# A change to a kernel

A Trainium2 kernel in Tile. Each change is traced through the code before it is run; then its result is given, and at the end why.

## The inputs

From the reference program:

~~~python
D_MODEL = 2048
BATCH = 1
SEQ = 256
DEPTH = 1
CHUNK = 64
Q_BLOCK = 128
D_CONV = D_MODEL // 2
CONV_GROUPS = 8
CONV_K = 3
QK_NOPE = 128
QK_ROPE = 64
V_HEAD = 128
MLA_HEADS = (D_MODEL // 2) // V_HEAD
D_ATTN_OUT = MLA_HEADS * V_HEAD
Q_LORA = D_MODEL // 4
KV_LORA = D_MODEL // 4
ROPE_THETA = 10000.0
D_MIX = D_CONV + D_ATTN_OUT
IN_SPLIT_SIZES = (D_CONV, D_CONV, D_CONV, Q_LORA, KV_LORA, QK_ROPE)
IN_COLS = sum(IN_SPLIT_SIZES)
PEER_HEADS = 8
PEER_N_KEYS = 128
PEER_N_EXPERTS = PEER_N_KEYS * PEER_N_KEYS
PEER_QDIM = 256
PEER_TOPK = 16
PEER_TOKEN_BLOCK = 128
N_MOD = 6
EPS = 1e-6
NEG_INF = -1e30
kernel_name = 'hybrid_conv_mla_peer_adaln_block'
_drawn_inputs = setup_inputs
def setup_inputs(seed: int = 0) -> dict:
    key = jax.random.key(seed)
    ks = jax.random.split(key, 20)
    f32 = jnp.float32
    nrm = lambda k, shape, s: jax.random.normal(k, shape, f32) * s
    gain = lambda k, shape: 1.0 + 0.02 * jax.random.normal(k, shape, f32)
    L = DEPTH
    return {
        'x': jax.random.normal(ks[0], (BATCH, SEQ, D_MODEL), f32),
        'c': jax.random.normal(ks[1], (BATCH, D_MODEL), f32),
        'w_ada': nrm(ks[2], (L, D_MODEL, N_MOD * D_MODEL), 0.5 * D_MODEL ** -0.5),
        'b_ada': nrm(ks[3], (L, N_MOD * D_MODEL), 0.02),
        'g_norm_mix': gain(ks[4], (L, D_MODEL)),
        'w_in': nrm(ks[5], (L, D_MODEL, IN_COLS), D_MODEL ** -0.5),
        'conv_w': nrm(ks[6], (L, CONV_K, D_CONV), CONV_K ** -0.5),
        'g_q_lat': gain(ks[7], (L, Q_LORA)),
        'w_uq': nrm(ks[8], (L, Q_LORA, MLA_HEADS * (QK_NOPE + QK_ROPE)), Q_LORA ** -0.5),
        'g_kv_lat': gain(ks[9], (L, KV_LORA)),
        'w_ukv': nrm(ks[10], (L, KV_LORA, MLA_HEADS * (QK_NOPE + V_HEAD)), KV_LORA ** -0.5),
        'g_out_conv': gain(ks[11], (L, D_CONV)),
        'g_out_attn': gain(ks[12], (L, D_ATTN_OUT)),
        'w_out': nrm(ks[13], (L, D_MIX, D_MODEL), D_MIX ** -0.5),
        'g_norm_ffn': gain(ks[14], (L, D_MODEL)),
        'peer_w_q': nrm(ks[15], (L, D_MODEL, PEER_HEADS * PEER_QDIM), D_MODEL ** -0.5),
        'peer_sub_keys': nrm(ks[16], (L, PEER_HEADS, 2, PEER_N_KEYS, PEER_QDIM // 2), (PEER_QDIM // 2) ** -0.5),
        'peer_u': nrm(ks[17], (L, PEER_N_EXPERTS, D_MODEL), D_MODEL ** -0.5),
        'peer_v': nrm(ks[18], (L, PEER_N_EXPERTS, D_MODEL), PEER_HEADS ** -0.5),
        'g_final': gain(ks[19], (D_MODEL,)),
    }
def setup_inputs(seed=0):
    import zlib
    import numpy as np
    out = dict(_drawn_inputs(seed))
    spreads = {}
    factors = {'g_norm_mix': 6.227,
     'g_q_lat': 8.0,
     'g_kv_lat': 8.0,
     'g_out_conv': 53.746,
     'g_out_attn': 21.419,
     'g_norm_ffn': 24.758,
     'g_final': 24.733}
    for name, (base, spread) in spreads.items():
        noise = np.random.default_rng([zlib.crc32(name.encode()), seed]).standard_normal(out[name].shape)
        drawn = base * np.exp(spread * noise) if base else spread * noise
        out[name] = __import__('jax').numpy.asarray(drawn.astype(out[name].dtype))
    for name, factor in factors.items():
        out[name] = (out[name] * factor).astype(out[name].dtype)
    return out
~~~

## The kernel

This version passes the check below. Parts that the changes do not touch are left out, as marked.

~~~python
from contextlib import ExitStack
import numpy as np
import concourse.bass as bass
import concourse.tile as tile
from concourse import mybir
from concourse._compat import with_exitstack
F32 = mybir.dt.float32
F32R = mybir.dt.float32r
BF = mybir.dt.bfloat16
U32 = mybir.dt.uint32
AF = mybir.ActivationFunctionType
ALU = mybir.AluOpType
AX = mybir.AxisListType
PSUM = bass.MemoryType.PSUM
DRAM = bass.MemoryType.DRAM
D = 2048
T = 256
NC_ = D // 128
EPS = 1e-6
NEG = -1e30
HEADS = 8
PHEADS = 8
TOPK = 16
NBLK = 128
UPART = 64
WRAW = 3
SIDE = 3.4
HP = 100
PACE = 0.86
ABLK = 8
TB = 16
VEC = {}
_off = 0
for _n, _w in (("c", 16), ("b_ada", 80), ("g_norm_mix", 16), ("g_norm_ffn", 16), ("conv_w", 24),
               ("g_q_lat", 4), ("g_kv_lat", 4), ("g_out_conv", 8), ("g_out_attn", 8)):
    VEC[_n] = _off
    _off += _w
NVEC = _off
@with_exitstack
def hybrid_block_kernel(
    ctx: ExitStack,
    tc: tile.TileContext,
    xT: bass.AP,
    vecs: bass.AP,
    w_ada: bass.AP,
    w_in: bass.AP,
    w_uq: bass.AP,
    w_ukv: bass.AP,
    w_out: bass.AP,
    w_q: bass.AP,
    keys: bass.AP,
    peer_u: bass.AP,
    peer_v: bass.AP,
    b_gtf: bass.AP,
    g_final: bass.AP,
    c_rope: bass.AP,
    c_mask: bass.AP,
    c_mats: bass.AP,
    out: bass.AP,
):
    nc = tc.nc
    V, S, PE = nc.vector, nc.scalar, nc.tensor
    cst = ctx.enter_context(tc.tile_pool(name="cst", bufs=1))
    wp = ctx.enter_context(tc.tile_pool(name="wp", bufs=2))
    psp = ctx.enter_context(tc.tile_pool(name="psp", bufs=8, space=PSUM))
    drp = ctx.enter_context(tc.tile_pool(name="drp", bufs=1, space=DRAM))
    gd = drp.tile([T // TB, 128, 128, TB], F32, name="gd")
    xd = drp.tile([2, 128, 2048], F32, name="xd")
    def ps_tile(name):
        return psp.tile([128, 512], F32, tag="ps", name=name)
    vec = cst.tile([128, NVEC], F32, name="vec")
    S.dma_start(vec, vecs)
    mats = cst.tile([128, 2, 128], F32, name="mats")
    S.dma_start(mats, c_mats)
    ident = mats[:, 0]
    perm = mats[:, 1]
    ones = cst.tile([128, 128], F32, name="ones")
    V.memset(ones, 1.0)
    iota = cst.tile([128, 128], F32, name="iota")
    nc.gpsimd.iota(iota, pattern=[[1, 128]], base=0, channel_multiplier=0,
                   allow_small_or_imprecise_dtypes=True)
    modc = cst.tile([128, 5, 16], F32, name="modc")
    cact = cst.tile([128, 16], F32, name="cact")
    def vcol(name, i):
        o = VEC[name] + i
        return vec[:, o:o + 1]
    def load_raw(src, name):
        raw = wp.tile([128, 2048], F32, tag="wraw", name=name, bufs=WRAW)
        nc.sync.dma_start(raw, src)
        return raw
    def load_split(src, name):
        raw = load_raw(src, "r" + name)
        hi = wp.tile([128, 2048], F32R, tag="whi", name="h" + name)
        S.activation(hi, raw, AF.Copy)
        lo = wp.tile([128, 2048], F32R, tag="wlo", name="l" + name)
        V.tensor_tensor(lo, raw, hi.bitcast(F32), ALU.subtract)
        return hi, lo
    def split_to(src, hi, lo):
        S.activation(hi, src, AF.Copy)
        V.tensor_tensor(lo, src, hi.bitcast(F32), ALU.subtract)
    def mm3(dst, w, rhs, ncx, woff=0, sets=None):
        whi, wlo = w
        rhi, rlo = rhs
        sets = sets or (tuple(range(ncx)),)
        for cs in sets:
            for c in cs:
                sl = slice((woff + c) * 128, (woff + c + 1) * 128)
                PE.matmul(dst, lhsT=whi[:, sl], rhs=rhi[:, c], start=(c == sets[0][0]), stop=False)
                PE.matmul(dst, lhsT=whi[:, sl], rhs=rlo[:, c], start=False, stop=False)
            for c in cs:
                sl = slice((woff + c) * 128, (woff + c + 1) * 128)
                PE.matmul(dst, lhsT=wlo[:, sl], rhs=rhi[:, c], start=False, stop=(c == sets[-1][-1]))
    def rstd_of(pool, tag, ss, n, shape, name, bufs):
        def mk(k):
            return pool.tile(shape, F32, tag=tag, name=f"{name}{k}", bufs=bufs)
        v = mk("v")
        V.tensor_scalar(v, ss, 1.0 / n, EPS, ALU.mult, ALU.add)
        r = mk("r")
        S.activation(r, v, AF.Sqrt)
        V.reciprocal(r, r)
        V.scalar_tensor_tensor(v, v, -0.5, r, ALU.mult, ALU.mult)
        V.tensor_tensor(v, v, r, ALU.mult)
        V.scalar_tensor_tensor(r, v, 1.5, r, ALU.add, ALU.mult)
        return r
    def ada_acc(acc, m, k):
        raw = load_raw(w_ada[m, k], f"ada{m}_{k}")
        if k == 0:
            V.tensor_scalar(acc, raw, cact[:, 0:1], None, ALU.mult)
        else:
            V.scalar_tensor_tensor(acc, raw, cact[:, k:k + 1], acc, ALU.mult, ALU.add)
    with tc.tile_pool(name="pre", bufs=1) as pre:
        def s2(name):
            return pre.tile([128, 512], F32, tag="s2", name=name, bufs=6)
        def t8(name, dt=F32, shape=(128, 8, 256)):
            return pre.tile(list(shape), dt, tag="t8", name=name, bufs=6)
        xt = pre.tile([128, 16, 256], F32, name="xt")
        for i in range(2):
            S.dma_start(xt[:, 8 * i:8 * i + 8], xT[:, 8 * i:8 * i + 8])
        rope_t = pre.tile([128, 2, 256], F32, name="rope_t")
        mask_t = pre.tile([128, 2, 512], F32, name="mask_t")
        ec = s2("ec")
        S.activation(ec[:, :16], vec[:, :16], AF.Exp, scale=-1.0)
        V.tensor_scalar(ec[:, :16], ec[:, :16], 1.0, None, ALU.add)
        V.reciprocal(ec[:, :16], ec[:, :16])
        V.tensor_tensor(cact, vec[:, :16], ec[:, :16], ALU.mult)
        pending = []
        def spawn(gen):
            pending.append(gen)
            step(gen)
        def step(gen):
            if next(gen, StopIteration) is StopIteration:
                pending.remove(gen)
        def tick():
            for gen in list(pending):
                step(gen)
        def drain():
            while pending:
                tick()
        def ada_finish(m, acc):
            p = ps_tile(f"adaps{m}")
            for j in range(16):
                PE.matmul(p[:, j:j + 1], lhsT=acc[:, j * 128:(j + 1) * 128], rhs=ones[:, 0:1],
                          start=True, stop=True)
            b = VEC["b_ada"] + 16 * m
            V.tensor_tensor(modc[:, m], p[:, :16], vec[:, b:b + 16], ALU.add)
            if m in (1, 4):
                g = VEC["g_norm_mix" if m == 1 else "g_norm_ffn"]
                V.scalar_tensor_tensor(modc[:, m], modc[:, m], 1.0, vec[:, g:g + 16], ALU.add, ALU.mult)
        def ada_stream(ms):
            for m in ms:
                acc = t8(f"acc{m}", shape=(128, 2048))
                for k in range(16):
                    ada_acc(acc, m, k)
                    if k == 15:
                        ada_finish(m, acc)
                    yield
        def small(name, n):
            return pre.tile([128, n], F32, tag="sm", name=name, bufs=6)
        def ss_cols(dst, sq, i):
            for tt in range(2):
                PE.matmul(dst[:, 2 * i + tt:2 * i + tt + 1], lhsT=sq[:, tt * 128:(tt + 1) * 128],
                          rhs=ones[:, 0:1], start=True, stop=True)
        def rstd_cols(ps, k, n, nm):
            v = small(nm + "v", 8)[:, :k]
            V.tensor_scalar(v, ps[:, :k], 1.0 / n, EPS, ALU.mult, ALU.add)
            r = small(nm + "r", 8)[:, :k]
            S.activation(r, v, AF.Sqrt)
            V.reciprocal(r, r)
            V.scalar_tensor_tensor(v, v, -0.5, r, ALU.mult, ALU.mult)
            V.tensor_tensor(v, v, r, ALU.mult)
            V.scalar_tensor_tensor(r, v, 1.5, r, ALU.add, ALU.mult)
            return r
        def rstd_bc(r, cols, nm):
            pb = ps_tile(nm)
            for i, c in enumerate(cols):
                PE.matmul(pb[:, i * 128:(i + 1) * 128], lhsT=r[:, c:c + 1].to_broadcast([128, 128]),
                          rhs=ident, start=True, stop=True)
            return pb
        def htile(name):
            return (cst.tile([128, 16, 256], F32R, tag="hhi", name=name + "hi"),
                    cst.tile([128, 16, 256], F32R, tag="hlo", name=name + "lo"))
        def shift_split(src, shift, hi, lo):
            S.activation(hi, src, AF.Identity, bias=shift)
            V.scalar_tensor_tensor(lo, src, shift, hi.bitcast(F32), ALU.add, ALU.subtract)
        for _ in ada_stream((1,)):
            pass
        sacc = s2("sacc")
        for c in range(16):
            sq = s2(f"xsq{c}")
            S.activation(sq[:, :256], xt[:, c], AF.Square)
            if c == 0:
                V.tensor_copy(sacc[:, :256], sq[:, :256])
            else:
                V.tensor_tensor(sacc[:, :256], sacc[:, :256], sq[:, :256], ALU.add)
        pss = ps_tile("xss")
        ss_cols(pss, sacc, 0)
        r0 = rstd_cols(pss, 2, D, "n0")
        rb0 = rstd_bc(r0, (0, 1), "n0b")
        xs = [t8(f"xs{i}") for i in range(2)]
        for c in range(16):
            V.scalar_tensor_tensor(xs[c // 8][:, c % 8], xt[:, c], modc[:, 1, c:c + 1], rb0[:, :256],
                                   ALU.mult, ALU.mult)
        nc.gpsimd.dma_start(rope_t, c_rope)
        nc.gpsimd.dma_start(mask_t, c_mask)
        for _ in ada_stream((0,)):
            pass
        h = htile("h")
        for c in range(16):
            shift_split(xs[c // 8][:, c % 8], modc[:, 0, c:c + 1], h[0][:, c], h[1][:, c])
        ada = ada_stream((2, 4, 3))
        pace = [0.0]
        def feed(x):
            tick()
            pace[0] += x
            while pace[0] >= 1.0:
                pace[0] -= 1.0
                next(ada, None)
        def proj(src, nt, rhs, nm, sets=None):
            w = load_split(src[nt], f"{nm}{nt}")
            p = ps_tile(f"p{nm}{nt}")
            mm3(p[:, :256], w, rhs, 16, sets=sets)
            feed(PACE)
            return p[:, :256]
        lat = t8("lat")
        lathi = t8("lathi", F32R)
        latlo = t8("latlo", F32R)
        krT = pre.tile([128, 256], F32, name="krT")
        kr2 = pre.tile([128, 2, 256], F32, name="kr2")
        V.memset(kr2, 0.0)
        qrT = pre.tile([128, 4, 256], F32, name="qrT")
        m32 = cst.tile([128, 16, 256], F32, tag="big16", name="m32")
        def lat_chain(which, gname):
            sl = slice(4 * which, 4 * which + 4)
            lsq = s2(f"lsq{which}")
            acc = s2(f"lacc{which}")
            for i in range(2):
                S.activation(lsq.rearrange("p (c t) -> p c t", c=2),
                             lat[:, 4 * which + 2 * i:4 * which + 2 * i + 2], AF.Square)
                if i == 0:
                    V.tensor_tensor(acc[:, :256], lsq[:, :256], lsq[:, 256:], ALU.add)
                else:
                    V.tensor_tensor(acc[:, 256:], lsq[:, :256], lsq[:, 256:], ALU.add)
            V.tensor_tensor(acc[:, :256], acc[:, :256], acc[:, 256:], ALU.add)
            pl = ps_tile(f"ssl{which}")
            ss_cols(pl, acc, 0)
            r = rstd_cols(pl, 2, 512, f"rl{which}")
            yield
            rb = rstd_bc(r, (0, 1), f"rlb{which}")[:, :256]
            for c in range(4):
                i = 4 * which + c
                V.scalar_tensor_tensor(lat[:, i], lat[:, i], vcol(gname, c), rb, ALU.mult, ALU.mult)
            split_to(lat[:, sl], lathi[:, sl], latlo[:, sl])
        def rope(dst, raw, nm, after=None):
            yield
            sw = ps_tile(nm + "sw")
            PE.matmul(sw[:, :256], lhsT=perm, rhs=raw, start=True, stop=True)
            t2 = s2(nm + "t2")
            V.tensor_tensor(t2[:, :256], sw[:, :256], rope_t[:, 1], ALU.mult)
            V.tensor_tensor(dst, raw, rope_t[:, 0], ALU.mult)
            V.tensor_tensor(dst, dst, t2[:, :256], ALU.add)
            if after is not None:
                after()
        def kr_place():
            for i in range(2):
                V.tensor_copy(kr2[64 * i:64 * i + 64, i], krT[64 * i:64 * i + 64])
        def group_norm(g0, ng, nm):
            sg = ps_tile(nm + "ss")
            for i in range(0, ng, 2):
                sq = s2(f"{nm}sq{i}")
                S.activation(sq.rearrange("p (c t) -> p c t", c=2), m32[:, g0 + i:g0 + i + 2], AF.Square)
                for j in range(2):
                    ss_cols(sg, sq[:, j * 256:(j + 1) * 256], i + j)
            r = rstd_cols(sg, 2 * ng, 128, nm)
            yield
            for i in range(0, ng, 2):
                pb = rstd_bc(r, range(2 * i, 2 * i + 4), f"{nm}b{i}")
                for j in range(2):
                    g = g0 + i + j
                    gcol = vcol("g_out_conv", g) if g < 8 else vcol("g_out_attn", g - 8)
                    V.scalar_tensor_tensor(m32[:, g], m32[:, g], gcol, pb[:, j * 256:(j + 1) * 256],
                                           ALU.mult, ALU.mult)
        def conv_group(g):
            nt = 9 + 3 * g
            pc = proj(w_in, nt + 1, h, "win")
            cs = s2(f"cs{g}")
            S.activation(cs[:, :256], pc, AF.Copy)
            ph = proj(w_in, nt + 2, h, "win")
            z = s2(f"z{g}")
            V.memset(z[:, 0:2], 0.0)
            V.tensor_tensor(z[:, 2:258], cs[:, :256], ph, ALU.mult)
            y = m32[:, g]
            V.tensor_scalar(y, z[:, 0:256], vcol("conv_w", g), None, ALU.mult)
            V.scalar_tensor_tensor(y, z[:, 1:257], vcol("conv_w", 8 + g), y, ALU.mult, ALU.add)
            V.scalar_tensor_tensor(y, z[:, 2:258], vcol("conv_w", 16 + g), y, ALU.mult, ALU.add)
            pb = proj(w_in, nt, h, "win")
            V.tensor_tensor(y, y, pb, ALU.mult)
        def uq_tile(j):
            w = load_split(w_uq[j], f"wuq{j}")
            for n2 in range(2):
                p = ps_tile(f"puq{j}_{n2}")
                pv = p.rearrange("p (n t) -> p n t", n=2)
                for i in range(2):
                    mm3(pv[:, i], w, (lathi[:, 0:4], latlo[:, 0:4]), 4, woff=(2 * n2 + i) * 4)
                i0 = 4 * j + 2 * n2
                if i0 < 8:
                    S.activation(qnT[:, i0:i0 + 2], pv, AF.Copy)
                else:
                    raw = s2(f"qraw{i0}")
                    S.activation(raw, p, AF.Copy)
                    for i in range(2):
                        spawn(rope(qrT[:, i0 - 8 + i], raw[:, i * 256:(i + 1) * 256], f"qr{i0 + i}"))
            feed(PACE)
        def uk_tile(j):
            w = load_split(w_ukv[j], f"wuk{j}")
            for n2 in range(2):
                p = ps_tile(f"puk{j}_{n2}")
                pv = p.rearrange("p (n t) -> p n t", n=2)
                for i in range(2):
                    mm3(pv[:, i], w, (lathi[:, 4:8], latlo[:, 4:8]), 4, woff=(2 * n2 + i) * 4)
                i0 = 4 * j + 2 * n2
                S.activation(knT[:, i0:i0 + 2], pv, AF.Copy)
            feed(PACE)
        def uv_tile(j):
            whi, wlo = load_split(w_ukv[2 + j], f"wuv{j}")
            for tt in range(2):
                p = ps_tile(f"puv{j}_{tt}")
                tsl = slice(tt * 128, (tt + 1) * 128)
                for c in range(4):
                    csl = slice(c * 512, (c + 1) * 512)
                    PE.matmul(p, lhsT=lathi[:, 4 + c, tsl], rhs=whi[:, csl], start=(c == 0), stop=False)
                    PE.matmul(p, lhsT=latlo[:, 4 + c, tsl], rhs=whi[:, csl], start=False, stop=False)
                for c in range(4):
                    csl = slice(c * 512, (c + 1) * 512)
                    PE.matmul(p, lhsT=lathi[:, 4 + c, tsl], rhs=wlo[:, csl], start=False, stop=(c == 3))
                S.activation(vt[:, tt, j * 512:(j + 1) * 512], p, AF.Copy)
            feed(PACE)
        ATT_SCALE = float(192 ** -0.5)
        def attend(qt, h0):
            nk = qt + 1
            kv = 128 * nk
            G = 4 // nk
            qs = slice(qt * 128, (qt + 1) * 128)
            nm = f"at{qt}_{h0}"
            p = ps_tile(nm + "s")
            for g in range(G):
                hh = h0 + g
                dst = p[:, g * kv:(g + 1) * kv]
                PE.matmul(dst, lhsT=qnT[:, hh, qs], rhs=knT[:, hh, :kv], start=True, stop=False)
                PE.matmul(dst, lhsT=qrT[:, hh // 2, qs], rhs=kr2[:, hh % 2, :kv],
                          start=False, stop=True)
            s = s2(nm + "sm")
            V.scalar_tensor_tensor(s, p, ATT_SCALE, mask_t[:, qt], ALU.mult, ALU.add)
            st = pre.tile([128, 3, 4], F32, tag="st", name=nm + "st", bufs=3)
            sv = s.rearrange("p (g k) -> p g k", g=G)
            V.tensor_reduce(st[:, 0, :G], sv, AX.X, ALU.max, negate=True)
            for g in range(G):
                S.activation(sv[:, g], sv[:, g], AF.Exp, bias=st[:, 0, g:g + 1],
                             accum_out=st[:, 1, g:g + 1])
            V.reciprocal(st[:, 2, :G], st[:, 1, :G])
            V.tensor_tensor(sv, sv, st[:, 2, :G].unsqueeze(2).to_broadcast([128, G, kv]), ALU.mult)
            yield
            yield
            pt = ps_tile(nm + "pt")
            for i in range(4):
                PE.transpose(pt[:, i * 128:(i + 1) * 128], s[:, i * 128:(i + 1) * 128], ident)
            ptT = s2(nm + "ptT")
            S.activation(ptT, pt, AF.Copy)
            yield
            po = ps_tile(nm + "po")
            for g in range(G):
                hh = h0 + g
                for kt in range(nk):
                    i = g * nk + kt
                    PE.matmul(po[:, g * 128:(g + 1) * 128], lhsT=vt[:, kt, hh * 128:(hh + 1) * 128],
                              rhs=ptT[:, i * 128:(i + 1) * 128], start=(kt == 0), stop=(kt == nk - 1))
            S.activation(m32[:, 8 + h0:8 + h0 + G, qs],
                         po[:, :G * 128].rearrange("p (g t) -> p g t", g=G), AF.Copy)
        for which, gname in ((0, "g_q_lat"), (1, "g_kv_lat")):
            for c in range(4):
                i = 4 * which + c
                p = proj(w_in, i, h, "win")
                S.activation(lat[:, i], p, AF.Copy)
            spawn(lat_chain(which, gname))
        p = proj(w_in, 8, h, "win")
        kraw = s2("kraw")
        S.activation(kraw[:, :256], p, AF.Copy)
        spawn(rope(krT, kraw[:, :256], "kr", kr_place))
        conv_group(0)
        qnT = t8("qnT")
        knT = t8("knT")
        vt = pre.tile([128, 2, 1024], F32, tag="t8", name="vt", bufs=6)
        for j in (2, 0, 1):
            uq_tile(j)
        for j in range(2):
            uk_tile(j)
        for j in range(2):
            uv_tile(j)
        units = {1: (0, 0), 2: (1, 0), 3: (1, 2), 4: (0, 4), 5: (1, 4), 6: (1, 6)}
        for g in range(1, 8):
            if g in units:
                spawn(attend(*units[g]))
            if g == 7:
                spawn(group_norm(4, 2, "cn1"))
            conv_group(g)
            if g == 3:
                spawn(group_norm(0, 4, "cn0"))
            if g == 4:
                spawn(group_norm(8, 4, "an0"))
            if g == 6:
                tick()
                spawn(group_norm(12, 4, "an1"))
        drain()
        mg = htile("mg")
        for c in (0, 2, 8, 10, 12, 14, 4):
            split_to(m32[:, c:c + 2], mg[0][:, c:c + 2], mg[1][:, c:c + 2])
        spawn(group_norm(6, 2, "cn2"))
        sets = ((0, 1, 2, 3, 8, 9, 10, 11, 12, 13, 14, 15, 4, 5), (6, 7))
        xs1 = [t8(f"xs1_{i}") for i in range(2)]
        x1 = cst.tile([128, 2, 2048], F32, tag="big16", name="x1")
        sacc1 = s2("sacc1")
        def wout_evict(dt, p):
            V.scalar_tensor_tensor(xt[:, dt], p, modc[:, 2, dt:dt + 1], xt[:, dt], ALU.mult, ALU.add)
            sq = s2(f"x1sq{dt}")
            S.activation(sq[:, :256], xt[:, dt], AF.Square)
            if dt == 0:
                V.tensor_copy(sacc1[:, :256], sq[:, :256])
            else:
                V.tensor_tensor(sacc1[:, :256], sacc1[:, :256], sq[:, :256], ALU.add)
        def wout_scale(dt):
            V.tensor_scalar(xs1[dt // 8][:, dt % 8], xt[:, dt], modc[:, 4, dt:dt + 1], None, ALU.mult)
        ws = [load_split(w_out[dt], f"wout{dt}") for dt in range(2)]
        pw = [ps_tile(f"pwout{dt}") for dt in range(2)]
        for k in range(2):
            for dt in range(2):
                whi, wlo = ws[dt]
                for c in sets[k]:
                    sl = slice(c * 128, (c + 1) * 128)
                    PE.matmul(pw[dt][:, :256], lhsT=whi[:, sl], rhs=mg[0][:, c],
                              start=(k == 0 and c == sets[0][0]), stop=False)
                    PE.matmul(pw[dt][:, :256], lhsT=whi[:, sl], rhs=mg[1][:, c], start=False, stop=False)
                for c in sets[k]:
                    sl = slice(c * 128, (c + 1) * 128)
                    PE.matmul(pw[dt][:, :256], lhsT=wlo[:, sl], rhs=mg[0][:, c], start=False,
                              stop=(k == 1 and c == sets[1][-1]))
            if k == 0:
                drain()
                split_to(m32[:, 6:8], mg[0][:, 6:8], mg[1][:, 6:8])
                feed(2 * PACE)
        for dt in range(2):
            wout_evict(dt, pw[dt][:, :256])
        for dt in range(2, 16):
            p = proj(w_out, dt, mg, "wout")
            wout_evict(dt, p)
            if dt >= 8:
                wout_scale(2 * (dt - 8))
                wout_scale(2 * (dt - 8) + 1)
        for _ in ada:
            pass
        h2 = htile("h2")
        pss1 = ps_tile("x1ss")
        ss_cols(pss1, sacc1, 0)
        rb1 = rstd_bc(rstd_cols(pss1, 2, D, "n1"), (0, 1), "n1b")
        for c in range(0, 16, 2):
            xv = xs1[c // 8][:, c % 8:c % 8 + 2]
            V.tensor_tensor(xv, xv, rb1[:, :256].unsqueeze(1).to_broadcast([128, 2, 256]), ALU.mult)
            for j in range(2):
                shift_split(xv[:, j], modc[:, 3, c + j:c + j + 1], h2[0][:, c + j], h2[1][:, c + j])
        for tt in range(2):
            for d4 in range(4):
                p = ps_tile(f"x1p{tt}_{d4}")
                for j in range(4):
                    PE.transpose(p[:, j * 128:(j + 1) * 128],
                                 xt[:, 4 * d4 + j, tt * 128:(tt + 1) * 128], ident)
                S.activation(x1[:, tt, d4 * 512:(d4 + 1) * 512], p, AF.Copy)
            S.dma_start(xd[tt], x1[:, tt])
    ap_ = ctx.enter_context(tc.tile_pool(name="ap", bufs=1))
    gp = ctx.enter_context(tc.tile_pool(name="gp", bufs=2))
    sp = ctx.enter_context(tc.tile_pool(name="sp", bufs=1))
    def a8(name, shape=(128, 8, 256)):
        return ap_.tile(list(shape), F32, tag="A", name=name, bufs=UPART // ABLK)
    def g8(name, shape):
        return gp.tile(list(shape), F32, tag="G", name=name)
# ... lines 503 to 511 left out
    def m1(name, dt=F32):
        return sp.tile([128, 256], dt, tag="m1", name=name, bufs=4)
    def e2(name):
        return sp.tile([128, 512], F32, tag="e2", name=name, bufs=4)
    def top16(dv, di, s_, tmp):
        V.max(dv[:, 0:8], s_)
        V.max_index(di[:, 0:8], dv[:, 0:8], s_)
        V.match_replace(tmp, dv[:, 0:8], s_, -3.0e38)
        V.max(dv[:, 8:16], tmp)
        V.max_index(di[:, 8:16], dv[:, 8:16], tmp)
    def key_scores(q4):
        for tt in range(2):
            ps = ps_tile(f"psc{q4}_{tt}")
            for j in range(4):
                hp = 4 * q4 + j
                PE.matmul(ps[:, j * 128:(j + 1) * 128],
                          lhsT=qT[hp // 8][:, hp % 8, tt * 128:(tt + 1) * 128], rhs=keyT[:, hp],
                          start=True, stop=True)
            S.activation(sc[tt][:, 4 * q4:4 * q4 + 4].rearrange("p a b -> p (a b)"), ps, AF.Copy)
    def key_topk(q4):
        for tt in range(2):
            for hp in range(4 * q4, 4 * q4 + 4):
                top16(svs[tt][:, hp], sis[tt][:, hp], sc[tt][:, hp], e2(f"tmp{tt}_{hp}")[:, :128])
    for nt in range(16):
# ... lines 536 to 545 left out
    def oh_make(tt, q):
        ohs = []
        for j in range(2):
            oh = e2(f"oh{tt}_{q}_{j}").rearrange("p (j a i) -> p j a i", j=2, a=2)
            for jj in range(2):
                t = tt * 128 + q * 4 + 2 * j + jj
                V.tensor_scalar(oh[:, jj, 0], iota, i2T[:, t:t + 1], None, ALU.is_equal)
                V.tensor_scalar(oh[:, jj, 1], iota, i1T[:, t:t + 1], gT[:, t:t + 1],
                                ALU.is_equal, ALU.mult)
            ohs.append(oh)
        return ohs
# ... lines 557 to 570 left out
    def side_steps():
# ... lines 572 to 576 left out
        for tt in range(2):
            V.tensor_copy(sifs[tt], sis[tt])
            tk = sp.tile([128, 2048], F32, tag="tk", name=f"tk{tt}")
# ... lines 580 to 631 left out
        yield 0.1
    def gtf_steps(acc):
        for k in range(16):
            ada_acc(acc, 5, k)
            yield
    def gtf_finish(acc):
        bt = g8("bt", (128, 2048))
        nc.gpsimd.dma_start(bt, b_gtf.partition_broadcast(128))
        for j in range(4):
            p = ps_tile(f"gtfp{j}")
            sl = slice(j * 512, (j + 1) * 512)
            PE.matmul(p, lhsT=ones, rhs=acc[:, sl], start=True, stop=True)
            V.tensor_tensor(acc[:, sl], p, bt[:, sl], ALU.add)
# ... lines 645 to 647 left out
    for part in range(nparts):
# ... lines 649 to 667 left out
        if part == 0:
            for _ in side:
                pass
            gtf = sp.tile([128, 2048], F32, tag="tk", name="gtf")
# ... lines 672 to 711 left out
        if not last:
            oacc = cst.tile([128, 2, 2048], F32, tag="big16", name="oacc")
        for tt in range(2):
# ... lines 715 to 725 left out
            if last:
                fs = sp.tile([128, 4], F32, tag="fs", name=f"fs{tt}", bufs=2)
# ... lines 728 to 731 left out
                fsum = sp.tile([128, 1], F32, tag="fsum", name=f"fsum{tt}", bufs=2)
# ... lines 733 to 738 left out
def _col(a):
    a = np.asarray(a).reshape(-1, 128)
    return np.ascontiguousarray(a.T)
def _lhs_tiles(w):
    k, n = w.shape
    return np.ascontiguousarray(w.reshape(k // 128, 128, n // 128, 128).transpose(2, 1, 0, 3)).reshape(
        n // 128, 128, k)
def _consts():
    f = np.float32
    inv = (f(1.0) / (f(10000.0) ** (np.arange(0, 64, 2, dtype=f) / f(64)))).astype(f)
    ang = (np.arange(T, dtype=f)[:, None] * inv[None, :]).astype(f)
    cos, sin = np.cos(ang).T, np.sin(ang).T
    rope = np.empty((128, 2, T), f)
    rope[:, 0] = np.tile(cos, (4, 1))
    rope[:, 1] = np.concatenate([-sin, sin, -sin, sin], 0)
    mask = np.zeros((128, 2, 512), f)
    q = np.arange(128)
    m0 = np.where((np.arange(128)[None] // 64) <= (q[:, None] // 64), f(0), f(NEG))
    m1 = np.where((np.arange(256)[None] // 64) <= ((q[:, None] + 128) // 64), f(0), f(NEG))
    mask[:, 0] = np.tile(m0, (1, 4))
    mask[:, 1] = np.tile(m1, (1, 2))
    mats = np.zeros((128, 2, 128), f)
    mats[:, 0] = np.eye(128, dtype=f)
    pm = np.zeros((128, 128), f)
    for p in range(128):
        pm[p ^ 32, p] = 1.0
    mats[:, 1] = pm
    return rope, mask, mats
def kernel(**inputs):
    import concourse.bacc as _bacc
    import concourse.tile as _tile
    from concourse import mybir as _mybir
    from concourse.bass_utils import run_bass_kernel_spmd as _run
    a = {k: np.asarray(v) for k, v in inputs.items()}
    D2 = D // 2
    xT = np.ascontiguousarray(a["x"].reshape(T, 16, 128).transpose(2, 1, 0))
    vecs = np.concatenate([_col(a["c"]), _col(a["b_ada"][0][:5 * D]), _col(a["g_norm_mix"]),
                           _col(a["g_norm_ffn"]), _col(a["conv_w"]), _col(a["g_q_lat"]),
                           _col(a["g_kv_lat"]), _col(a["g_out_conv"]), _col(a["g_out_attn"])], 1)
    w_ada = np.ascontiguousarray(a["w_ada"][0].reshape(16, 128, 6, D).transpose(2, 0, 1, 3))
    w_in = a["w_in"][0]
    o = 3 * D2
    conv = w_in[:, :o].reshape(D, 3, 8, 128).transpose(0, 2, 1, 3).reshape(D, o)
    kr = w_in[:, o + 1024:]
    w_in = _lhs_tiles(np.concatenate([w_in[:, o:o + 1024], kr, kr, conv], 1))
    uq = a["w_uq"][0].reshape(512, 8, 192)
    uq = np.concatenate([uq[:, :, :128].reshape(512, 1024), uq[:, :, 128:].reshape(512, 512)], 1)
    uq = _lhs_tiles(uq).reshape(3, 4, 128, 512).transpose(0, 2, 1, 3).reshape(3, 128, 2048)
    ukv = a["w_ukv"][0].reshape(512, 8, 2, 128)
    uk = _lhs_tiles(ukv[:, :, 0].reshape(512, 1024)).reshape(2, 4, 128, 512).transpose(0, 2, 1, 3)
    uv = ukv[:, :, 1].reshape(4, 128, 2, 512).transpose(2, 1, 0, 3)
    ukv = np.concatenate([uk.reshape(2, 128, 2048), uv.reshape(2, 128, 2048)], 0)
    w_out = _lhs_tiles(a["w_out"][0])
    w_q = _lhs_tiles(a["peer_w_q"][0])
    keys = a["peer_sub_keys"][0].reshape(16, 128, 128).transpose(2, 0, 1)
    pu = a["peer_u"][0].reshape(128, 128, 16, 128).transpose(0, 3, 2, 1).reshape(128, 128, 2048)
    pv = a["peer_v"][0].reshape(128, 128, 2048)
    rope, mask, mats = _consts()
    named = [("xT", xT), ("vecs", vecs), ("w_ada", w_ada), ("w_in", w_in), ("w_uq", uq), ("w_ukv", ukv),
             ("w_out", w_out), ("w_q", w_q), ("keys", keys), ("peer_u", pu), ("peer_v", pv),
             ("b_gtf", a["b_ada"][0][5 * D:]), ("g_final", a["g_final"]),
             ("c_rope", rope), ("c_mask", mask), ("c_mats", mats)]
    nc = _bacc.Bacc("TRN2", target_bir_lowering=False, num_devices=1)
    arrays, args = {}, []
    for name, arr in named:
        arr = np.ascontiguousarray(arr)
        arrays[f"in_{name}_dram"] = arr
        args.append(nc.dram_tensor(f"in_{name}_dram", arr.shape, _mybir.dt.from_np(arr.dtype),
                                   kind="ExternalInput").ap())
    args.append(nc.dram_tensor("out_0_dram", (T, D), _mybir.dt.from_np(np.dtype("float32")),
# ... lines 809 to 811 left out
    r = _run(nc, [arrays], core_ids=[0])
    return r.results[0]["out_0_dram"].reshape(1, T, D)
~~~

## The check

Each version is built for the chip and then run in the instruction-level simulator with its race detector on. The run must end, and the outputs must be finite and agree with the reference within bounds. A version can fail by a data race, a semaphore race, a deadlock, NaN or inf, wrong values, a read of memory that it has not written, or a refusal by the build. The simulator fills memory that was never written with NaN and refuses most reads of bytes that still belong to an earlier tile. Tile gives a tile its slot at its first write; tiles of one tag take their slots in the order in which the code first writes them, while other ready work may be reordered; a deadlock over slots is found when the kernel is built.

## Change 1, to the kernel above

~~~diff
--- before.py
+++ after.py
@@ -43,7 +43,9 @@
     xT: bass.AP,
     vecs: bass.AP,
     w_ada: bass.AP,
+    w_ada01: bass.AP,
     w_in: bass.AP,
+    w_in0: bass.AP,
     w_uq: bass.AP,
     w_ukv: bass.AP,
     w_out: bass.AP,
@@ -79,6 +81,9 @@
     iota = cst.tile([128, 128], F32, name="iota")
     nc.gpsimd.iota(iota, pattern=[[1, 128]], base=0, channel_multiplier=0,
                    allow_small_or_imprecise_dtypes=True)
+    zsel = cst.tile([128, 31], F32, name="zsel")
+    V.memset(zsel, 0.0)
+    V.memset(zsel[:, 15:16], 1.0)
     modc = cst.tile([128, 5, 16], F32, name="modc")
     cact = cst.tile([128, 16], F32, name="cact")
     def vcol(name, i):
@@ -123,7 +128,7 @@
         V.scalar_tensor_tensor(r, v, 1.5, r, ALU.add, ALU.mult)
         return r
     def ada_acc(acc, m, k):
-        raw = load_raw(w_ada[m, k], f"ada{m}_{k}")
+        raw = load_raw(w_ada[m - 2, k], f"ada{m}_{k}")
         if k == 0:
             V.tensor_scalar(acc, raw, cact[:, 0:1], None, ALU.mult)
         else:
@@ -159,20 +164,28 @@
         def ada_finish(m, acc):
             p = ps_tile(f"adaps{m}")
             for j in range(16):
-                PE.matmul(p[:, j:j + 1], lhsT=acc[:, j * 128:(j + 1) * 128], rhs=ones[:, 0:1],
-                          start=True, stop=True)
-            b = VEC["b_ada"] + 16 * m
-            V.tensor_tensor(modc[:, m], p[:, :16], vec[:, b:b + 16], ALU.add)
+                PE.matmul(p[:16, :128], lhsT=zsel[:, 15 - j:31 - j], rhs=acc[:, j * 128:(j + 1) * 128],
+                          start=(j == 0), stop=(j == 15))
+            row = s2(f"adarow{m}")
+            V.tensor_copy(row[:16, :128], p[:16, :128])
+            yield
+            PE.transpose(p[:, 256:272], row[:16, :128], ident[:16, :16])
+            ada_cols(m, 0, p[:, 256:272])
+        def ada_cols(m, c0, src):
+            n = src.shape[-1]
+            b = VEC["b_ada"] + 16 * m + c0
+            dst = modc[:, m, c0:c0 + n]
+            V.tensor_tensor(dst, src, vec[:, b:b + n], ALU.add)
             if m in (1, 4):
-                g = VEC["g_norm_mix" if m == 1 else "g_norm_ffn"]
-                V.scalar_tensor_tensor(modc[:, m], modc[:, m], 1.0, vec[:, g:g + 16], ALU.add, ALU.mult)
+                g = VEC["g_norm_mix" if m == 1 else "g_norm_ffn"] + c0
+                V.scalar_tensor_tensor(dst, dst, 1.0, vec[:, g:g + n], ALU.add, ALU.mult)
         def ada_stream(ms):
             for m in ms:
                 acc = t8(f"acc{m}", shape=(128, 2048))
                 for k in range(16):
                     ada_acc(acc, m, k)
                     if k == 15:
-                        ada_finish(m, acc)
+                        spawn(ada_finish(m, acc))
                     yield
         def small(name, n):
             return pre.tile([128, n], F32, tag="sm", name=name, bufs=6)
@@ -202,8 +215,8 @@
         def shift_split(src, shift, hi, lo):
             S.activation(hi, src, AF.Identity, bias=shift)
             V.scalar_tensor_tensor(lo, src, shift, hi.bitcast(F32), ALU.add, ALU.subtract)
-        for _ in ada_stream((1,)):
-            pass
+        nc.gpsimd.dma_start(rope_t, c_rope)
+        nc.gpsimd.dma_start(mask_t, c_mask)
         sacc = s2("sacc")
         for c in range(16):
             sq = s2(f"xsq{c}")
@@ -214,19 +227,56 @@
                 V.tensor_tensor(sacc[:, :256], sacc[:, :256], sq[:, :256], ALU.add)
         pss = ps_tile("xss")
         ss_cols(pss, sacc, 0)
-        r0 = rstd_cols(pss, 2, D, "n0")
-        rb0 = rstd_bc(r0, (0, 1), "n0b")
-        xs = [t8(f"xs{i}") for i in range(2)]
-        for c in range(16):
-            V.scalar_tensor_tensor(xs[c // 8][:, c % 8], xt[:, c], modc[:, 1, c:c + 1], rb0[:, :256],
-                                   ALU.mult, ALU.mult)
-        nc.gpsimd.dma_start(rope_t, c_rope)
-        nc.gpsimd.dma_start(mask_t, c_mask)
-        for _ in ada_stream((0,)):
-            pass
+        rb0 = rstd_bc(rstd_cols(pss, 2, D, "n0"), (0, 1), "n0b")
+        r0 = pre.tile([128, 256], F32, name="r0")
+        V.tensor_copy(r0, rb0[:, :256])
         h = htile("h")
-        for c in range(16):
-            shift_split(xs[c // 8][:, c % 8], modc[:, 0, c:c + 1], h[0][:, c], h[1][:, c])
+        NG0 = w_in0.shape[0]
+        pin = [ps_tile(f"pin{i}") for i in range(2 * NG0)]
+        for q in range(4):
+            for m in (1, 0):
+                acc = s2(f"acc{m}_{q}")
+                for kg in range(4):
+                    raw = t8(f"ada{m}_{q}_{kg}", shape=(128, 4, 512))
+                    nc.sync.dma_start(raw.rearrange("p a b -> p (a b)"), w_ada01[q, 1 - m, kg])
+                    for j in range(4):
+                        k = 4 * kg + j
+                        if k == 0:
+                            V.tensor_scalar(acc, raw[:, j], cact[:, 0:1], None, ALU.mult)
+                        else:
+                            V.scalar_tensor_tensor(acc, raw[:, j], cact[:, k:k + 1], acc, ALU.mult, ALU.add)
+                p = ps_tile(f"adaps{m}_{q}")
+                for j in range(4):
+                    PE.matmul(p[:, j:j + 1], lhsT=acc[:, j * 128:(j + 1) * 128], rhs=ones[:, 0:1],
+                              start=True, stop=True)
+                ada_cols(m, 4 * q, p[:, :4])
+                if m == 1:
+                    xs = s2(f"xs{q}a"), s2(f"xs{q}b")
+                    xsv = [x_.rearrange("p (c t) -> p c t", c=2) for x_ in xs]
+                    for j in range(4):
+                        c = 4 * q + j
+                        V.scalar_tensor_tensor(xsv[j // 2][:, j % 2], xt[:, c], modc[:, 1, c:c + 1], r0,
+                                               ALU.mult, ALU.mult)
+            w0 = [load_split(w_in0[g, q], f"win0_{g}_{q}") for g in range(1)]
+            for j in range(4):
+                c = 4 * q + j
+                shift_split(xsv[j // 2][:, j % 2], modc[:, 0, c:c + 1], h[0][:, c], h[1][:, c])
+            for g in range(NG0):
+                whi, wlo = w0[g] if g < len(w0) else load_split(w_in0[g, q], f"win0_{g}_{q}")
+                for n in range(4):
+                    dst = pin[2 * g + n // 2][:, (n % 2) * 256:(n % 2) * 256 + 256]
+                    for j in range(4):
+                        c = 4 * q + j
+                        sl = slice((4 * n + j) * 128, (4 * n + j + 1) * 128)
+                        PE.matmul(dst, lhsT=whi[:, sl], rhs=h[0][:, c],
+                                  start=(c == 0 and n % 2 == 0), stop=False, skip_group_check=True)
+                        PE.matmul(dst, lhsT=whi[:, sl], rhs=h[1][:, c], start=False, stop=False,
+                                  skip_group_check=True)
+                    for j in range(4):
+                        c = 4 * q + j
+                        sl = slice((4 * n + j) * 128, (4 * n + j + 1) * 128)
+                        PE.matmul(dst, lhsT=wlo[:, sl], rhs=h[0][:, c], start=False, stop=(c == 15),
+                                  skip_group_check=True)
         ada = ada_stream((2, 4, 3))
         pace = [0.0]
         def feed(x):
@@ -299,12 +349,18 @@
                     gcol = vcol("g_out_conv", g) if g < 8 else vcol("g_out_attn", g - 8)
                     V.scalar_tensor_tensor(m32[:, g], m32[:, g], gcol, pb[:, j * 256:(j + 1) * 256],
                                            ALU.mult, ALU.mult)
-        def conv_group(g):
-            nt = 9 + 3 * g
-            pc = proj(w_in, nt + 1, h, "win")
+        agenda = {}
+        tiles_done = [0]
+        def wtile(nt):
+            for gen in agenda.pop(tiles_done[0], ()):
+                spawn(gen())
+            tiles_done[0] += 1
+            return proj(w_in, nt, h, "win")
+        def conv_group(g, ps=None):
+            nt = 3 * g - 3
             cs = s2(f"cs{g}")
-            S.activation(cs[:, :256], pc, AF.Copy)
-            ph = proj(w_in, nt + 2, h, "win")
+            S.activation(cs[:, :256], ps[1] if ps else wtile(nt + 1), AF.Copy)
+            ph = ps[2] if ps else wtile(nt + 2)
             z = s2(f"z{g}")
             V.memset(z[:, 0:2], 0.0)
             V.tensor_tensor(z[:, 2:258], cs[:, :256], ph, ALU.mult)
@@ -312,8 +368,7 @@
             V.tensor_scalar(y, z[:, 0:256], vcol("conv_w", g), None, ALU.mult)
             V.scalar_tensor_tensor(y, z[:, 1:257], vcol("conv_w", 8 + g), y, ALU.mult, ALU.add)
             V.scalar_tensor_tensor(y, z[:, 2:258], vcol("conv_w", 16 + g), y, ALU.mult, ALU.add)
-            pb = proj(w_in, nt, h, "win")
-            V.tensor_tensor(y, y, pb, ALU.mult)
+            V.tensor_tensor(y, y, ps[0] if ps else wtile(nt), ALU.mult)
         def uq_tile(j):
             w = load_split(w_uq[j], f"wuq{j}")
             for n2 in range(2):
@@ -395,17 +450,19 @@
                               rhs=ptT[:, i * 128:(i + 1) * 128], start=(kt == 0), stop=(kt == nk - 1))
             S.activation(m32[:, 8 + h0:8 + h0 + G, qs],
                          po[:, :G * 128].rearrange("p (g t) -> p g t", g=G), AF.Copy)
+        def pin_nt(i):
+            return pin[i // 2][:, (i % 2) * 256:(i % 2) * 256 + 256]
         for which, gname in ((0, "g_q_lat"), (1, "g_kv_lat")):
-            for c in range(4):
-                i = 4 * which + c
-                p = proj(w_in, i, h, "win")
-                S.activation(lat[:, i], p, AF.Copy)
+            for c in range(2):
+                i = 4 * which + 2 * c
+                S.activation(lat[:, i:i + 2], pin[i // 2].rearrange("p (c t) -> p c t", c=2), AF.Copy)
             spawn(lat_chain(which, gname))
-        p = proj(w_in, 8, h, "win")
         kraw = s2("kraw")
-        S.activation(kraw[:, :256], p, AF.Copy)
+        S.activation(kraw[:, :256], pin_nt(8), AF.Copy)
         spawn(rope(krT, kraw[:, :256], "kr", kr_place))
-        conv_group(0)
+        conv_group(0, [pin_nt(9 + i) for i in range(3)])
+        conv_group(1)
+        drain()
         qnT = t8("qnT")
         knT = t8("knT")
         vt = pre.tile([128, 2, 1024], F32, tag="t8", name="vt", bufs=6)
@@ -415,20 +472,21 @@
             uk_tile(j)
         for j in range(2):
             uv_tile(j)
-        units = {1: (0, 0), 2: (1, 0), 3: (1, 2), 4: (0, 4), 5: (1, 4), 6: (1, 6)}
-        for g in range(1, 8):
-            if g in units:
-                spawn(attend(*units[g]))
-            if g == 7:
-                spawn(group_norm(4, 2, "cn1"))
+        drain()
+        agenda.update({
+            3: [lambda: attend(0, 0)],
+            5: [lambda: attend(1, 0)],
+            7: [lambda: attend(1, 2)],
+            9: [lambda: attend(0, 4)],
+            10: [lambda: group_norm(0, 4, "cn0")],
+            11: [lambda: attend(1, 4)],
+            12: [lambda: group_norm(8, 4, "an0")],
+            13: [lambda: attend(1, 6)],
+            16: [lambda: group_norm(4, 2, "cn1")],
+            18: [lambda: group_norm(12, 4, "an1")],
+        })
+        for g in range(2, 8):
             conv_group(g)
-            if g == 3:
-                spawn(group_norm(0, 4, "cn0"))
-            if g == 4:
-                spawn(group_norm(8, 4, "an0"))
-            if g == 6:
-                tick()
-                spawn(group_norm(12, 4, "an1"))
         drain()
         mg = htile("mg")
         for c in (0, 2, 8, 10, 12, 14, 4):
@@ -775,12 +833,17 @@
     vecs = np.concatenate([_col(a["c"]), _col(a["b_ada"][0][:5 * D]), _col(a["g_norm_mix"]),
                            _col(a["g_norm_ffn"]), _col(a["conv_w"]), _col(a["g_q_lat"]),
                            _col(a["g_kv_lat"]), _col(a["g_out_conv"]), _col(a["g_out_attn"])], 1)
-    w_ada = np.ascontiguousarray(a["w_ada"][0].reshape(16, 128, 6, D).transpose(2, 0, 1, 3))
+    w_ada = a["w_ada"][0].reshape(16, 128, 6, D)
+    ada01 = w_ada[:, :, 1::-1].reshape(4, 4, 128, 2, 4, 512).transpose(4, 3, 0, 2, 1, 5)
+    ada01 = np.ascontiguousarray(ada01).reshape(4, 2, 4, 128, 2048)
+    w_ada = w_ada[:, :, 2:].transpose(2, 0, 1, 3)
     w_in = a["w_in"][0]
     o = 3 * D2
     conv = w_in[:, :o].reshape(D, 3, 8, 128).transpose(0, 2, 1, 3).reshape(D, o)
     kr = w_in[:, o + 1024:]
     w_in = _lhs_tiles(np.concatenate([w_in[:, o:o + 1024], kr, kr, conv], 1))
+    w_in0 = w_in[:12].reshape(3, 4, 128, 4, 512).transpose(0, 3, 2, 1, 4).reshape(3, 4, 128, 2048)
+    w_in = w_in[12:]
     uq = a["w_uq"][0].reshape(512, 8, 192)
     uq = np.concatenate([uq[:, :, :128].reshape(512, 1024), uq[:, :, 128:].reshape(512, 512)], 1)
     uq = _lhs_tiles(uq).reshape(3, 4, 128, 512).transpose(0, 2, 1, 3).reshape(3, 128, 2048)
@@ -794,7 +857,7 @@
     pu = a["peer_u"][0].reshape(128, 128, 16, 128).transpose(0, 3, 2, 1).reshape(128, 128, 2048)
     pv = a["peer_v"][0].reshape(128, 128, 2048)
     rope, mask, mats = _consts()
-    named = [("xT", xT), ("vecs", vecs), ("w_ada", w_ada), ("w_in", w_in), ("w_uq", uq), ("w_ukv", ukv),
+    named = [("xT", xT), ("vecs", vecs), ("w_ada", w_ada), ("w_ada01", ada01), ("w_in", w_in), ("w_in0", w_in0), ("w_uq", uq), ("w_ukv", ukv),
              ("w_out", w_out), ("w_q", w_q), ("keys", keys), ("peer_u", pu), ("peer_v", pv),
              ("b_gtf", a["b_ada"][0][5 * D:]), ("g_final", a["g_final"]),
              ("c_rope", rope), ("c_mask", mask), ("c_mats", mats)]
~~~

### Trace

1. Hunks in order.
 - Arguments `w_ada01` and `w_in0` are added.
 - `zsel` [128,31] is added in pool `cst`.
 - `ada_acc` indexes `w_ada[m - 2, k]`.
 - `ada_finish` becomes a generator with one `yield`. It uses one `ps` tile and one `s2` tile; `ada_cols` writes `modc`.
 - `ada_stream` calls `spawn(ada_finish(m, acc))`.
 - The head is rewritten: streams for m=1 and m=0 go in quarters through `t8` raws, with `s2` acc/xs, six `pin` PSUM tiles and `r0`.
 - `wtile`, `agenda` and `conv_group(g, ps)` are added, with `nt = 3 * g - 3`.
 - The first twelve w_in tiles come from `pin`. Two `drain()` calls are added.
 - The `units` loop becomes an agenda.
 - The host reshapes `w_ada`, `w_ada01`, `w_in0` and `w_in`.
 - `PACE = 0.86`, the w_out loop and `for _ in ada: pass` are not in the diff.

2. Host layouts. `w_ada[:, :, 1::-1]` puts m=1 at index 0, and the kernel reads `w_ada01[q, 1 - m, kg]`. The transpose (4,3,0,2,1,5) gives q, m, kg, p, j, 512, which matches `raw[:, j]` with k = 4kg+j. `w_in0` becomes [g, q, p, n, 512], so the slice `(4 * n + j) * 128` is contraction chunk c = 4q+j of tile 4g+n. The old nt = 9+3g less 12 is 3g-3; conv group 1 starts at 0 and group 7 ends at 20, which fits the 21 tiles left in `w_in`. The indices agree.

3. Do two groups sharing one `pin` bank clear each other? `start=(c == 0 and n % 2 == 0)` fires once per bank, at q=0, n=0 or 2, j=0. The odd n writes columns 256:512 with start False. The Trainium skill's PSUM page says first_mm clears the bits of the whole bank, and that a later write without it overwrites where the bit is clear. So n odd overwrites at c=0 and adds afterwards. This is the page's idiom of disjoint columns, and both groups become ready from the same `whi` and `h`, in code order. Closed.

4. PSUM slots: `pss`, the `rb0` bank, `adaps1_0` and `adaps0_0` precede the six `pin` tiles in write order. With six held, two of eight slots remain for `adaps1_q` and `adaps0_q`, each read at once by `ada_cols`. After q=3, `lat` copies free `pin[0]` and `pin[1]` before `lat_chain(0)` writes its bank. No cycle.

5. `s2` and `t8`. In a quarter the live `s2` tiles are one acc and two xs, at most four with the next acc, out of six. The `t8` raws are consumed one by one. Later `lathi, latlo, acc2, qnT, knT, vt` make six; `lat` is released because the added `drain()` before `qnT` finishes both `lat_chain` generators. `acc4` is first written after `acc2` has been read by its sixteen matmuls, and `lathi` is free after `uv_tile(1)`. No cycle.

6. `ada_finish` arithmetic. `zsel[:, 15 - j:31 - j]` is 16 wide and its ones column is at index j: j=0 gives 15:31 with the one at 0; j=15 gives 0:16 with the one at 15. Row j of `p[:16, :128]` thus gets the column sums of chunk j, and other rows get zeros. The group starts at j=0 and stops at j=15. The transpose takes [16,128] to [128,16] with `ident[:16, :16]`; PSUM is read by V only. The operands are legal and `zsel` is wholly memset first.

7. Agenda. At 10, `cn0` needs conv groups 0 to 3; group 3 uses tiles 6, 7, 8. At 12, `an0` needs attend(1,2), spawned at 7: its three remaining steps run in the ticks of tiles 7, 8 and 9. At 16, `cn1` needs group 5, tiles 12 to 14. At 18, `an1` needs attend(1,6), spawned at 13 and ended at 15. All writes precede their reads.

8. Who completes `modc[:, 2]`, `[:, 4]` and `[:, 3]`, and when? Before `for _ in ada: pass`, only `feed` advances `ada`: `tick()`, then `pace[0] += x`, then one `next` per whole unit. Feed units in the new code: conv group 1 three, uq three, uk two, uv two, conv groups 2 to 7 eighteen. That is 28. `feed(2 * PACE)` brings 30. The w_out loop for dt=2..15 adds 14, giving 44. Total pace: 44 × 0.86 = 37.84, so 37 `next` calls. The old count was 9 + 3 + 7 + 21 + 2 + 14 = 56 units, 48.16, exactly the 48 steps of three streams. The twelve projections served by `pin` no longer feed.

9. `modc[:, 2]`: its 16th step needs 0.86n ≥ 16, n=19, inside the conv groups. The following tick runs the transpose and `ada_cols`. `wout_evict` reads it later. Closed.

10. `modc[:, 4]`: its last accumulation is step 32, needing n=38 (0.86 × 37 = 31.82, 0.86 × 38 = 32.68). Unit 38 is the feed of dt = 9, as dt=2 is unit 31. Yet `if dt >= 8: wout_scale(2 * (dt - 8))` runs at dt=8, unit 37, after 31 steps. `wout_scale(0)` traces `V.tensor_scalar(xs1[0][:, 0], xt[:, 0], modc[:, 4, 0:1], ...)` before any instruction writing `modc[:, 4]` has been traced. Could Tile order the write first? Its dependencies follow the traced access history, so a later write waits for the earlier read. At dt=9 the finish is spawned, but only its first half is traced; `ada_cols` comes at dt=10's tick, after `wout_scale(2)` and `(3)` have read too. Hence `xs1` chunks 0 to 3 are scaled by bytes no instruction has filled.

11. `modc[:, 3]`: `for _ in ada: pass` runs the remaining 11 steps without `tick()`. At k=15 of m=3, `spawn` steps the generator only to its `yield`, so the transpose and `ada_cols(3, ...)` stay in `pending`. The printed lines from there to the end of `pre` hold no `tick` or `drain`. So `shift_split(xv[:, j], modc[:, 3, c + j:...])` reads a column block never written, for all 16 chunks.

12. What do those bytes hold? `modc` is a `cst` tile, bufs=1 and its own tag; it already has its slot from the m=1 and m=0 writes. Blocks 3 and 4 were not covered by them, and no earlier tile held the `cst` bytes. So the simulator's NaN fill is there, not another tile's data. `xs1[0][:, 0:4]` turns NaN, then `h2`, then the query scores. The lines left out of `kernel` and `side_steps` cannot repair `modc` before these reads.

13. Forecast. Layouts, slots, PSUM bits and agenda hold, so the build should go through. The first certain fault is the dt=8 read of `modc[:, 4]` before its write; the unwritten `modc[:, 3]` follows it on every schedule. The root is a read of unwritten bytes in a partly written tile, and its expected form is NaN along the way, with G the close alternative in naming.

Verdict before the run: it produces NaN or inf (chance of passing: 3 in 100).

### Result

The version read memory that it had not written, or went out of bounds.

~~~text
RuntimeError: Attempt to read data for sbuf tensor modc_79 (id: 11) accessed memory that's uninitialized
~~~

## Trying a fix

Steps 10 and 11 found it: modc_79 in the message is `modc`, whose blocks 4 and 3 are read before `ada_cols` writes them. The message names no columns. The pace needs 48 steps from 44 units, and the deferred last finish needs a drain before `h2`.

~~~diff
--- before.py
+++ after.py
@@ -27,5 +27,5 @@
 SIDE = 3.4
 HP = 100
-PACE = 0.86
+PACE = 1.1
 ABLK = 8
 TB = 16
@@ -535,4 +535,5 @@
         for _ in ada:
             pass
+        drain()
         h2 = htile("h2")
         pss1 = ps_tile("x1ss")
~~~

By unit 30 the pace reaches 33, so m=4 is spawned at `feed(2 * PACE)` and finishes in the tick of dt=2, before `wout_scale(0)`. The drain completes m=3 before `shift_split`. `acc4` now starts at unit 16, after `uv_tile(1)` at unit 10, and `adarow2` meets few live `s2` tiles. The remaining risk is a use of `PACE` in a left-out line, or a later fault so far hidden. Chance of passing: 88 in 100.

The patched version passed the check.

The run bears out both edits together; no run tested either alone, and the patched version was not run on a chip. The patch cures the fault and keeps the quartered head. "The pace needs 48 steps from 44 units" is false: m=4 needs 32 steps early enough, and `for _ in ada: pass` makes the rest. Some interleaving of `ada` steps shifts earlier. Running the `wout_scale` calls after the drain would be another place.

## Why change 1 failed

A read must come after its write in program order, since Tile derives its waits from the accesses traced so far; here the simulator then refused bytes never written. Before the change, 42 units preceded dt=2, so `ada` had made 36 steps (36.12), and `ada_finish` wrote its block at once, with no tick needed.

The result on a chip would be wrong too: the reads come before, or without, the write, so stale bytes scale and shift the activations.

The trace in hindsight. The trace had the right cause, but expected NaN to spread where the simulator refused the read. Step 10 decided it, resting on the feed count of step 8.

Step 12 is false in "`xs1[0][:, 0:4]` turns NaN": the refused read of `modc` stops the run, so no product is formed. Step 13 is false in "its expected form is NaN along the way": it is a refused uninitialized read.

Step 11's second fault follows from the code, and the patched version removes it with `drain()`; no run showed it apart from the first. The message names the tile only, so which column was met first stays an inference.

The patched version's run supports the conclusions of steps 2 to 7, whose code it keeps. Step 5 gives a wrong reason, though: the tick in the first `feed` of `conv_group(1)` already ends both `lat_chain` generators, so the `drain()` before `qnT` finds nothing pending; `lat` is released all the same. Step 12's remark on `side_steps` touches left-out lines, without resting on them.

To carry over. When work is taken out of a loop that also paces a background generator, recount the generator's steps at each reader of its results. When its finish gains a `yield`, check that something still ticks it before those reads.
